# MLA prompt attention: latent-key projections moved to other PSUM banks, one key-weight transpose per head pair, and an earlier start for the next head's queries

A Trainium2 kernel in raw Bass, reviewed for correctness before it was run.

## The reference

~~~python
import math
import jax, jax.numpy as jnp
from jax import lax
import numpy as np
D_MODEL = 1024
BATCH = 1
SEQ = 512
DEPTH = 2
DEC_BATCH = 8
DEC_SEQ = 4
PAST_LEN = 1024
PAGE_SIZE = 128
N_META = 16
N_MIXERS = 2
N_MLA_LAYERS = (DEPTH + 1) // 2
N_LRU_LAYERS = DEPTH // 2
N_HEADS = 16
Q_LORA = 384
KV_LORA = 256
QK_NOPE = 64
QK_ROPE = 32
V_HEAD = 64
ROPE_THETA = 10000.0
ATTN_SCALE = (QK_NOPE + QK_ROPE) ** -0.5
Q_BLOCK = 128
LRU_WIDTH = D_MODEL
LRU_BLOCKS = 8
LRU_BLOCK = LRU_WIDTH // LRU_BLOCKS
CONV_W = 4
LRU_C = 8.0
D_FF = ((8 * D_MODEL + 3 * 256 - 1) // (3 * 256)) * 256
ALPHA = (2 * DEPTH) ** 0.25
BETA = (8 * DEPTH) ** -0.25
NORM_EPS = 1e-5
kernel_name = 'hybrid_mla_rglru_decoder_step'
def layer_norm(x, g, b):
    xf = x.astype(jnp.float32)
    mu = jnp.mean(xf, axis=-1, keepdims=True)
    var = jnp.mean(jnp.square(xf - mu), axis=-1, keepdims=True)
    y = (xf - mu) * lax.rsqrt(var + NORM_EPS) * g.astype(jnp.float32) + b.astype(jnp.float32)
    return y.astype(x.dtype)
def rms_norm(x, g):
    xf = x.astype(jnp.float32)
    y = xf * lax.rsqrt(jnp.mean(jnp.square(xf), axis=-1, keepdims=True) + NORM_EPS) * g.astype(jnp.float32)
    return y.astype(x.dtype)
def rope(x, pos):
    half = QK_ROPE // 2
    freqs = ROPE_THETA ** (-jnp.arange(half, dtype=jnp.float32) / half)
    ang = pos.astype(jnp.float32)[:, None] * freqs[None, :]
    cos, sin = jnp.cos(ang), jnp.sin(ang)
    if x.ndim == 4:
        cos, sin = cos[:, None, :], sin[:, None, :]
    xf = x.astype(jnp.float32)
    x1, x2 = xf[..., :half], xf[..., half:]
    out = jnp.concatenate([x1 * cos - x2 * sin, x2 * cos + x1 * sin], axis=-1)
    return out.astype(x.dtype)
def mla_project(x, pos, w_in, q_norm, w_q_up, kv_norm, w_uk):
    B, L, _ = x.shape
    z = x @ w_in
    cq = rms_norm(z[..., :Q_LORA], q_norm)
    ckv = rms_norm(z[..., Q_LORA:Q_LORA + KV_LORA], kv_norm)
    kr = rope(z[..., Q_LORA + KV_LORA:], pos)
    q = (cq @ w_q_up).reshape(B, L, N_HEADS, QK_NOPE + QK_ROPE)
    q_rope = rope(q[..., QK_NOPE:], pos)
    q_lat = jnp.einsum('blhn,chn->blhc', q[..., :QK_NOPE], w_uk)
    return q_lat, q_rope, ckv, kr
def mla_attend(q_lat, q_rope, c_kv, k_rope, q_pos, k_pos):
    s = (jnp.einsum('bqhc,bkc->bhqk', q_lat, c_kv).astype(jnp.float32)
         + jnp.einsum('bqhr,bkr->bhqk', q_rope, k_rope).astype(jnp.float32)) * ATTN_SCALE
    mask = k_pos[None, :] <= q_pos[:, None]
    p = jax.nn.softmax(jnp.where(mask, s, -jnp.inf), axis=-1)
    return jnp.einsum('bhqk,bkc->bqhc', p.astype(c_kv.dtype), c_kv)
def mla_prompt_attention(q_lat, q_rope, c_kv, k_rope):
    B, L = q_lat.shape[:2]
    n_blk = -(-L // Q_BLOCK)
    pad = n_blk * Q_BLOCK - L
    ql = jnp.pad(q_lat, ((0, 0), (0, pad), (0, 0), (0, 0)))
    qr = jnp.pad(q_rope, ((0, 0), (0, pad), (0, 0), (0, 0)))
    ql = ql.reshape(B, n_blk, Q_BLOCK, N_HEADS, KV_LORA).swapaxes(0, 1)
    qr = qr.reshape(B, n_blk, Q_BLOCK, N_HEADS, QK_ROPE).swapaxes(0, 1)
    qpos = jnp.arange(n_blk * Q_BLOCK).reshape(n_blk, Q_BLOCK)
    kpos = jnp.arange(L)
    o = lax.map(lambda a: mla_attend(a[0], a[1], c_kv, k_rope, a[2], kpos), (ql, qr, qpos))
    return o.swapaxes(0, 1).reshape(B, n_blk * Q_BLOCK, N_HEADS, KV_LORA)[:, :L]
def mla_output(o_lat, w_uv, w_o):
    B, L = o_lat.shape[:2]
    v = jnp.einsum('blhc,chv->blhv', o_lat, w_uv).reshape(B, L, N_HEADS * V_HEAD)
    return v @ w_o
def causal_conv(u, buf, w, b):
    L = u.shape[1]
    padded = jnp.concatenate([buf, u], axis=1)
    out = b + sum(padded[:, j:j + L] * w[j] for j in range(CONV_W))
    return out, padded[:, L:]
def rglru(xc, h0, w_a, b_a, w_i, b_i, lam):
    B, L, W = xc.shape
    xf = xc.astype(jnp.float32)
    xb = xf.reshape(B, L, LRU_BLOCKS, LRU_BLOCK)
    r = jax.nn.sigmoid(jnp.einsum('blnk,nkj->blnj', xb, w_a.astype(jnp.float32)).reshape(B, L, W) + b_a.astype(jnp.float32))
    i = jax.nn.sigmoid(jnp.einsum('blnk,nkj->blnj', xb, w_i.astype(jnp.float32)).reshape(B, L, W) + b_i.astype(jnp.float32))
    log_a = -LRU_C * r * jax.nn.softplus(-lam.astype(jnp.float32))
    a = jnp.exp(log_a)
    u = jnp.sqrt(jnp.maximum(-jnp.expm1(2.0 * log_a), 0.0)) * (i * xf)
    def step(h, au):
        h = au[0] * h + au[1]
        return h, h
    hT, hs = lax.scan(step, h0.astype(jnp.float32), (a.swapaxes(0, 1), u.swapaxes(0, 1)))
    return hs.swapaxes(0, 1), hT
def lru_mixer(x, h0, conv_buf, w_in, conv_w, conv_b, w_a, b_a, w_i, b_i, lam, w_o):
    z = x @ w_in
    xr, g = z[..., :LRU_WIDTH], z[..., LRU_WIDTH:]
    xc, new_buf = causal_conv(xr, conv_buf, conv_w, conv_b)
    hs, hT = rglru(xc, h0, w_a, b_a, w_i, b_i, lam)
    y = (hs.astype(x.dtype) * jax.nn.gelu(g)) @ w_o
    return y, hT.astype(x.dtype), new_buf
def swiglu(x, w_gu, w_down):
    z = x @ w_gu
    return (jax.nn.silu(z[..., :D_FF]) * z[..., D_FF:]) @ w_down
def setup_inputs(seed: int = 0) -> dict:
    key = jax.random.key(seed)
    ks = jax.random.split(key, 40)
    n_pages = PAST_LEN // PAGE_SIZE
    n_pool = (DEC_BATCH * n_pages * 5) // 4
    f32 = jnp.float32
    def nrm(k, shape, s):
        return jax.random.normal(k, shape, f32) * s
    perm = jax.random.permutation(ks[0], n_pool)[:DEC_BATCH * n_pages]
    page_table = perm.reshape(DEC_BATCH, n_pages).astype(jnp.int32)
    a_base = jax.random.uniform(ks[1], (N_LRU_LAYERS, LRU_WIDTH), f32, 0.9, 0.999) ** (1.0 / LRU_C)
    lam = jnp.log(a_base) - jnp.log1p(-a_base)
    return {
        'x_prompt': nrm(ks[2], (BATCH, SEQ, D_MODEL), 1.0),
        'x_sample': nrm(ks[3], (DEC_BATCH, DEC_SEQ, D_MODEL), 1.0),
        'cache_latent': nrm(ks[4], (N_MLA_LAYERS, n_pool, PAGE_SIZE, KV_LORA), 1.0),
        'cache_krope': nrm(ks[5], (N_MLA_LAYERS, n_pool, PAGE_SIZE, QK_ROPE), 1.0),
        'page_table': page_table,
        'state_lru_h': nrm(ks[6], (N_LRU_LAYERS, DEC_BATCH, LRU_WIDTH), 0.5),
        'state_conv': nrm(ks[7], (N_LRU_LAYERS, DEC_BATCH, CONV_W - 1, LRU_WIDTH), 1.0),
        'meta_tokens': nrm(ks[8], (N_META, D_MODEL), 1.0),
        'mla_w_in': nrm(ks[9], (N_MLA_LAYERS, D_MODEL, Q_LORA + KV_LORA + QK_ROPE), D_MODEL ** -0.5),
        'mla_q_norm': 1.0 + nrm(ks[10], (N_MLA_LAYERS, Q_LORA), 0.02),
        'mla_w_q_up': nrm(ks[11], (N_MLA_LAYERS, Q_LORA, N_HEADS * (QK_NOPE + QK_ROPE)), Q_LORA ** -0.5),
        'mla_kv_norm': 1.0 + nrm(ks[12], (N_MLA_LAYERS, KV_LORA), 0.02),
        'mla_w_uk': nrm(ks[13], (N_MLA_LAYERS, KV_LORA, N_HEADS, QK_NOPE), KV_LORA ** -0.5),
        'mla_w_uv': nrm(ks[14], (N_MLA_LAYERS, KV_LORA, N_HEADS, V_HEAD), KV_LORA ** -0.5),
        'mla_w_o': nrm(ks[15], (N_MLA_LAYERS, N_HEADS * V_HEAD, D_MODEL), BETA * (N_HEADS * V_HEAD) ** -0.5),
        'lru_w_in': nrm(ks[16], (N_LRU_LAYERS, D_MODEL, 2 * LRU_WIDTH), D_MODEL ** -0.5),
        'lru_conv_w': nrm(ks[17], (N_LRU_LAYERS, CONV_W, LRU_WIDTH), CONV_W ** -0.5),
        'lru_conv_b': nrm(ks[18], (N_LRU_LAYERS, LRU_WIDTH), 0.02),
        'lru_w_a': nrm(ks[19], (N_LRU_LAYERS, LRU_BLOCKS, LRU_BLOCK, LRU_BLOCK), LRU_BLOCK ** -0.5),
        'lru_b_a': nrm(ks[20], (N_LRU_LAYERS, LRU_WIDTH), 0.02),
        'lru_w_i': nrm(ks[21], (N_LRU_LAYERS, LRU_BLOCKS, LRU_BLOCK, LRU_BLOCK), LRU_BLOCK ** -0.5),
        'lru_b_i': nrm(ks[22], (N_LRU_LAYERS, LRU_WIDTH), 0.02),
        'lru_lambda': lam,
        'lru_w_o': nrm(ks[23], (N_LRU_LAYERS, LRU_WIDTH, D_MODEL), BETA * LRU_WIDTH ** -0.5),
        'ffn_w_gu': nrm(ks[24], (DEPTH, D_MODEL, 2 * D_FF), D_MODEL ** -0.5),
        'ffn_w_down': nrm(ks[25], (DEPTH, D_FF, D_MODEL), BETA * D_FF ** -0.5),
        'ln_g': 1.0 + nrm(ks[26], (DEPTH, 2, D_MODEL), 0.02),
        'ln_b': nrm(ks[27], (DEPTH, 2, D_MODEL), 0.02),
    }
def reference(x_prompt, x_sample, cache_latent, cache_krope, page_table, state_lru_h, state_conv, meta_tokens,
              mla_w_in, mla_q_norm, mla_w_q_up, mla_kv_norm, mla_w_uk, mla_w_uv, mla_w_o,
              lru_w_in, lru_conv_w, lru_conv_b, lru_w_a, lru_b_a, lru_w_i, lru_b_i, lru_lambda, lru_w_o,
              ffn_w_gu, ffn_w_down, ln_g, ln_b):
    Bp = x_prompt.shape[0]
    Bs, T = x_sample.shape[:2]
    past_len = page_table.shape[1] * cache_latent.shape[2]
    meta = jnp.broadcast_to(meta_tokens[None].astype(x_prompt.dtype), (Bp, N_META, D_MODEL))
    xp = jnp.concatenate([meta, x_prompt], axis=1)
    xs = x_sample
    Lp = xp.shape[1]
    pos_p = jnp.arange(Lp)
    pos_s = past_len + jnp.arange(T)
    kpos_s = jnp.arange(past_len + T)
    lat_p, kr_p, lat_s, kr_s = [], [], [], []
    hp_l, cp_l, hs_l, cs_l = [], [], [], []
    for i in range(DEPTH):
        if i % N_MIXERS == 0:
            a = i // N_MIXERS
            ql, qr, c, kr = mla_project(xp, pos_p, mla_w_in[a], mla_q_norm[a], mla_w_q_up[a], mla_kv_norm[a], mla_w_uk[a])
            mp = mla_output(mla_prompt_attention(ql, qr, c, kr), mla_w_uv[a], mla_w_o[a])
            lat_p.append(c)
            kr_p.append(kr)
            ql, qr, c, kr = mla_project(xs, pos_s, mla_w_in[a], mla_q_norm[a], mla_w_q_up[a], mla_kv_norm[a], mla_w_uk[a])
            c_past = cache_latent[a][page_table].reshape(Bs, past_len, KV_LORA)
            kr_past = cache_krope[a][page_table].reshape(Bs, past_len, QK_ROPE)
            c_all = jnp.concatenate([c_past.astype(c.dtype), c], axis=1)
            kr_all = jnp.concatenate([kr_past.astype(kr.dtype), kr], axis=1)
            ms = mla_output(mla_attend(ql, qr, c_all, kr_all, pos_s, kpos_s), mla_w_uv[a], mla_w_o[a])
            lat_s.append(c)
            kr_s.append(kr)
        else:
            b = i // N_MIXERS
            lw = (lru_w_in[b], lru_conv_w[b], lru_conv_b[b], lru_w_a[b], lru_b_a[b], lru_w_i[b], lru_b_i[b], lru_lambda[b], lru_w_o[b])
            h0 = jnp.zeros((Bp, LRU_WIDTH), xp.dtype)
            buf0 = jnp.zeros((Bp, CONV_W - 1, LRU_WIDTH), xp.dtype)
            mp, hT, bufT = lru_mixer(xp, h0, buf0, *lw)
            hp_l.append(hT)
            cp_l.append(bufT)
            ms, hT, bufT = lru_mixer(xs, state_lru_h[b].astype(xs.dtype), state_conv[b].astype(xs.dtype), *lw)
            hs_l.append(hT)
            cs_l.append(bufT)
        xp = layer_norm(ALPHA * xp + mp, ln_g[i, 0], ln_b[i, 0])
        xs = layer_norm(ALPHA * xs + ms, ln_g[i, 0], ln_b[i, 0])
        xp = layer_norm(ALPHA * xp + swiglu(xp, ffn_w_gu[i], ffn_w_down[i]), ln_g[i, 1], ln_b[i, 1])
        xs = layer_norm(ALPHA * xs + swiglu(xs, ffn_w_gu[i], ffn_w_down[i]), ln_g[i, 1], ln_b[i, 1])
    y_prompt = xp[:, N_META:]
    y_sample = xs
    return (y_prompt, y_sample,
            jnp.stack(lat_p), jnp.stack(kr_p), jnp.stack(lat_s), jnp.stack(kr_s),
            jnp.stack(hp_l), jnp.stack(cp_l), jnp.stack(hs_l), jnp.stack(cs_l))
_drawn_inputs = setup_inputs
def setup_inputs(seed=0):
    import zlib
    import numpy as np
    out = dict(_drawn_inputs(seed))
    spreads = {}
    factors = {'cache_latent': 2.924,
     'cache_krope': 5.466,
     'mla_q_norm': 8.0,
     'mla_kv_norm': 2.979,
     'lru_b_a': 8.0,
     'lru_b_i': 7.954}
    for name, (base, spread) in spreads.items():
        noise = np.random.default_rng([zlib.crc32(name.encode()), seed]).standard_normal(out[name].shape)
        drawn = base * np.exp(spread * noise) if base else spread * noise
        out[name] = __import__('jax').numpy.asarray(drawn.astype(out[name].dtype))
    for name, factor in factors.items():
        out[name] = (out[name] * factor).astype(out[name].dtype)
    return out
~~~

## The kernel before

This version passed the check below.

Parts that the change does not touch are left out, as marked.

~~~python
from contextlib import ExitStack
import numpy as np
import concourse.bass as bass
from concourse import mybir
F32 = mybir.dt.float32
F32R = mybir.dt.float32r
BF16 = mybir.dt.bfloat16
I32 = mybir.dt.int32
ALU = mybir.AluOpType
ACT = mybir.ActivationFunctionType
AX = mybir.AxisListType
P = 128
D = 1024
KD = D // P
SEQ, META = 512, 16
NP = SEQ + META
B, TS = 8, 4
NS = B * TS
T = NP + NS
TH = T // 2
HEADS, NOPE, ROPE, VH = 16, 64, 32, 64
QL_R, KV_R = 384, 256
KQ, KC = QL_R // P, KV_R // P
PAST, PAGE = 1024, 128
PAGES = PAST // PAGE
ROWS = HEADS * TS
FF = 2816
FT = FF // P
FH = FT // 2
CONV = 4
ALPHA = (2 * 2) ** 0.25
SCALE = (NOPE + ROPE) ** -0.5
EPS = 1e-5
LRU_C = 8.0
NEG = -1.0e30
PR_AT = (0, 128, 384, 768, 1280, 1808)
XR = T // 5
UP = 3 + NP
UL = UP + B * (3 + TS)
V_G, V_B, V_CW = 0, 32, 64
V_CB, V_BA, V_BI, V_LAM, V_QN, V_KN = 96, 104, 112, 120, 128, 131
NV = 133
C_IN = 0
C_WO = 3
C_FF0 = 7
C_LRU = 37
C_LO = 45
C_FF1 = 49
C_END = 79
W_MAX = FH * 2 * P
W_D = KD * 2 * P
W_LRU = W_D + 2 * P
# ... lines 53 to 59 left out
def chunk_loop(eng, base, n, body, head=0, tail=1):
# ... lines 61 to 71 left out
    for j in range(head + 2 * pairs, n):
        body(base + j, j, (base + j) // 2, (base + j) % 2)
def above_zero(v):
    return not isinstance(v, int) or v > 0
def trunk(nc, x_prompt, x_sample, cache_latent, cache_krope, page_table, state_lru_h, state_conv, meta_tokens,
# ... lines 77 to 81 left out
    N_POOL = cache_latent.shape[1]
    with ExitStack() as ctx:
# ... lines 84 to 116 left out
        LIMIT = nc.sbuf_top
        put = area(reg, LIMIT)
        z = put("z", [P, KQ + KC, T])
        krs = put("krs", [P, T])
        trig = put("trig", [P, T])
        pages = put("pages", [1, B * PAGES], I32)
        wuv = put("wuv", [P, KC, HEADS * VH])
        wq = [put(f"wq{s}", [P, KQ, P]) for s in range(2)]
        wuk = put("wuk", [P, KC, P])
        K = [put(f"K{s}", [P, NP]) for s in range(2)]
        Q = [put(f"Q{s}", [P, T]) for s in range(2)]
        rt = put("rt", [32, 2, T])
        Vs = [put(f"Vs{s}", [P, 5, VH]) for s in range(2)]
        lat = [put(f"lat{s}", [P, KV_R + ROPE]) for s in range(2)]
        cnew = put("cnew", [NS, KV_R + ROPE])
        late_at = reg + 50000
        qlat = put("qlat", [P, KC, B, HEADS, TS])
        qrot = put("qrot", [P, B, HEADS, TS])
        wukT = put("wukT", [NOPE, KV_R])
        mx = put("mx", [P, 2])
        rsum = put("rsum", [P, 4])
        Ctok = [put(f"Ctok{s}", [P, PAGES, KV_R + ROPE]) for s in range(2)]
        put = area(LIMIT - 28672, LIMIT)
        xin = put("xin", [XR, 5, D])
        prow = put("prow", [P, 2, P])
        srow = put("srow", [32, D])
        cst = put("cst", [P, P + B * NS])
        spt = put("spt", [P, 6, KD])
        put = area(ring_at, ring_end)
        zsq = put("zsq", [P, KQ + KC, T])
        put = area(ring_at, ring_end)
        V = put("V", [P, 5, HEADS * VH])
        Pr = [put(f"Pr{s}", [P, PR_AT[5]]) for s in range(2)]
        PT = put("PT", [P, 4, NP])
        PT4 = put("PT4", [META, META])
        put = area(ring_at, ring_end)
        CT = put("CT", [P, KC, PAST])
        CTR = put("CTR", [P, PAST])
# ... lines 155 to 159 left out
        OL = put("OL", [P, KC, HEADS, B, TS])
# ... lines 161 to 170 left out
        U = [put(f"U{s}", [P, UL]) for s in range(2)]
# ... lines 172 to 188 left out
        ps = ctx.enter_context(nc.psum_tensor("ps", [P, 8 * 512], F32))
        def pair(j, lo=0, hi=P):
            return ps[lo:hi, 1024 * j:1024 * j + 1024].rearrange("p (h c) -> p h c", h=2)[:, :, 0:TH]
        def halves(ap):
# ... lines 193 to 195 left out
        def sem(name):
            return ctx.enter_context(nc.semaphore(name))
# ... lines 198 to 236 left out
        FFN = [(C_FF0, 0), (C_FF1, 1)]
        @block.sync
        def _(sp):
# ... lines 240 to 242 left out
            def load(w, cols, c, u):
                slot_free(c)
                K_, W_ = w
# ... lines 246 to 253 left out
            sp.dma_start(xin[NP - 4 * XR:XR, 4, :], x_sample.rearrange("b t d -> (b t) d")).then_inc(in_x[4], 16)
            sp.dma_start(ident[:], c_ident).then_inc(in_id, 16)
            win = mla_w_in[0].rearrange("(k p) n -> p k n", p=P)
            for c in range(2):
# ... lines 258 to 268 left out
            sp.dma_start(cst[:, 0:P], c_mask).then_inc(in_cst, 16)
            sp.dma_start(cst[:, P:P + B * NS], c_smask).then_inc(in_cst, 16)
            sp.dma_start(trig[:], c_trig).then_inc(in_att, 16)
            sp.dma_start(wuv[:], mla_w_uv[0].rearrange("(k p) h v -> p k (h v)", p=P)).then_inc(in_att, 16)
# ... lines 273 to 275 left out
            for d0, s0, n in ((0, 512, 160), (160, 656, 16), (176, 640, 16), (192, 0, 64)):
                sp.dma_start(last[:, :, d0:d0 + n], win[:, :, s0:s0 + n]).then_inc(raw_in[0], 16)
            wo = mla_w_o[0].rearrange("(k p) n -> p k n", p=P)
            for j in range(2):
# ... lines 280 to 283 left out
            for u in range(2):
                sp.dma_start(wq[u][:, :, 0:hw], wqv[:, :, hw * u:hw * u + hw]).then_inc(wq_in[u], 16)
            sp.dma_start(wuk[:], wukv[:, :, 0:P]).then_inc(wuk_in, 16)
            def sample_pages(b, u):
                for n in range(PAGES):
                    page = sp.value_load(pages[0:1, bass.ds(b * PAGES + n, 1)], min_val=0, max_val=N_POOL - 1)
                    sp.dma_start(Ctok[u][:, n:n + 1, 0:KV_R],
                                 cache_latent[0, bass.ds(page, 1)].rearrange("a p c -> p a c")).then_inc(pg_in[u], 16)
                    sp.dma_start(Ctok[u][:, n:n + 1, KV_R:KV_R + ROPE],
                                 cache_krope[0, bass.ds(page, 1)].rearrange("a p c -> p a c")).then_inc(pg_in[u], 16)
            sp.wait_ge(s_xt, KD)
            sp.wait_ge(s_pt_, 2)
            sp.wait_ge(s_stt, 1)
            sp.wait_ge(s_cb, 3)
            sp.wait_ge(s_par, 26)
            sp.wait_ge(in_pg, 16)
            for u in range(2):
                sample_pages(u, u)
            with sp.Fori(0, HEADS // 2 - 1) as i:
                for u in range(2):
                    sp.wait_ge(q_sum, i * 2 + (u + 1))
                    sp.dma_start(wq[u][:, :, 0:hw], wqv[:, :, bass.ds(i * (2 * hw) + (u + 2) * hw, hw)]
                                 ).then_inc(wq_in[u], 16)
                sp.wait_ge(wt_sum, i * 2 + 2)
                sp.dma_start(wuk[:], wukv[:, :, bass.ds(i * P + P, P)]).then_inc(wuk_in, 16)
            with sp.Fori(0, B // 2 - 1) as i:
                for u in range(2):
                    sp.wait_ge(d_o, i * 2 + (u + 1))
                    sample_pages(i * 2 + (u + 2), u)
            for j in range(2, 4):
                load((KD, 256), lambda k0, k1: wo[:, k0:k1, 256 * j:256 * j + 256], C_WO + j, (C_WO + j) % 2)
            def load_gu(layer, half, c, j, q, u):
                gu = ffn_w_gu[layer].rearrange("(k p) n -> p k n", p=P)
                slot_free(c)
                view = raw[u][:, 0:W_D].rearrange("p (k n) -> p k n", k=KD)
                col = j * P + half * FH * P
                for k0, k1 in ((0, 4), (4, 8)):
                    sp.dma_start(view[:, k0:k1, 0:P], gu[:, k0:k1, bass.ds(col, P)]).then_inc(raw_in[u], 16)
                    sp.dma_start(view[:, k0:k1, P:2 * P], gu[:, k0:k1, bass.ds(col + FF, P)]).then_inc(raw_in[u], 16)
            def ffn(base, layer):
# ... lines 324 to 344 left out
            for t in range(5):
# ... lines 346 to 349 left out
                else:
                    sp.dma_start(y_sample.rearrange("b t d -> (b t) d"), yrow[0][0:NS, :]).then_inc(y_out[0], 16)
            sp.wait_ge(y_out[0], 48)
            sp.wait_ge(y_out[1], 32)
        @block.tensor
        def _(pe):
            def dense(jp, u, K_, W_, col, rh, rl, done, first=None):
                hi = wh[u][:, 0:K_ * W_].rearrange("p (k n) -> p k n", k=K_)
                lo = wl[u][:, 0:K_ * W_].rearrange("p (k n) -> p k n", k=K_)
# ... lines 359 to 366 left out
                mm.then_inc(done, 1)
            def chunk(c, u, K_, W_, rh, rl, first=None):
                pe.wait_ge(lo_ok, c + 1)
                if above_zero(c):
# ... lines 371 to 386 left out
            pe.wait_ge(in_par, 144)
            pe.transpose(ps[:, 0:96], prow[0:96, 0, :], ident[0:96, 0:96]).then_inc(s_pt_, 1)
            pe.transpose(ps[:, 96:NV], prow[0:NV - 96, 1, :], ident[0:NV - 96, 0:NV - 96]).then_inc(s_pt_, 1)
            pe.wait_ge(s_xe, 6)
            pe.wait_ge(in_st, 32)
# ... lines 392 to 402 left out
            for jp, tiles, o in ((2, range(KQ), 1), (3, range(KQ, KQ + KC), 2)):
# ... lines 404 to 408 left out
                mm.then_inc(s_zms, 1)
            pe.wait_ge(s_z, KQ + KC)
            pe.wait_ge(s_kr, 4)
            for t in range(6):
# ... lines 413 to 418 left out
                pe.transpose(ps[0:n, bank + KV_R:bank + KV_R + ROPE], krs[64:96, t0:t0 + n],
                             ident[64:96, 64:96]).then_inc(s_lt, 1)
            pe.wait_ge(in_att, 32)
            g = 0
            for kt in range(5):
                n = P if kt < 4 else META
                for h in range(2):
                    if g >= 6:
                        pe.wait_ge(s_ve if g % 2 == 0 else s_vd, (g - 6) // 2 + 1)
                    bank = 512 * (2 + g % 6)
                    for k in range(KC):
                        mm = pe.matmul(ps[0:n, bank:bank + 512], z[:, KQ + k, kt * P:kt * P + n],
                                       wuv[:, k, h * 512:(h + 1) * 512], start=(k == 0), stop=(k == KC - 1))
                    mm.then_inc(s_v, 1)
                    g += 1
            def keys(p):
                pe.wait_ge(wuk_in, (p + 1) * 16)
                for h in range(2):
                    for k in range(KC):
                        mm = pe.matmul(ps[:, 512 * h:512 * h + NP // 2], wuk[:, k, :],
                                       z[:, KQ + k, h * (NP // 2):(h + 1) * (NP // 2)], start=(k == 0), stop=(k == KC - 1))
                mm.then_inc(k_sum, 1)
            def queries(h, u, n):
                if n == 0:
                    pe.wait_ge(wq_sw, h * 2 + 2)
                for k in range(KQ):
                    mm = pe.matmul(ps[:, 512 * n:512 * n + TH], wq[u][:, k, :], z[:, k, n * TH:(n + 1) * TH],
                                   start=(k == 0), stop=(k == KQ - 1))
                if n == 1:
                    mm.then_inc(q_sum, 1)
            def scores(h, u, i):
                n = P if i < 4 else META
                bank = 512 * (2 + i % 2)
                if above_zero(h * 5 + (0, 0, 1, 2, 4)[i]):
                    pe.wait_ge(sc_exp, h * 5 + (0, 0, 1, 2, 4)[i])
# ... lines 454 to 458 left out
                else:
                    pe.matmul(ps[0:n, 1024:1536], q, K[u][:, 0:512], start=True, stop=True)
                    pe.matmul(ps[0:n, 1536:1536 + n], q, K[u][:, 512:NP], start=True, stop=False)
                    mm = pe.matmul(ps[0:n, 1536:1536 + n], identb[0:n, 0:n], maskb[0:n, 0:n], start=False, stop=True)
                mm.then_inc(sc_sum, 1)
            def turn(h, u, i):
                n = P if i < 4 else META
# ... lines 466 to 476 left out
            def outputs(h, u):
                pe.wait_ge(pt_rd, h * 6 + 6)
                pe.wait_ge(v_cp, h * 2 + 2)
                if above_zero(h):
                    pe.wait_ge(o_lo, h)
                hp = NP // 2
                for j in range(5):
# ... lines 484 to 489 left out
                        at = 512 * (6 + half) + q0 - half * hp
                        mm = pe.matmul(ps[64 * u:64 * u + VH, at:at + q1 - q0], Vs[u][0:kk, j, :],
                                       PT[:, j, q0:q1] if j < 4 else PT4[:],
                                       start=(j == 0), stop=(j == 4 or (half == 0 and j == 2)))
                mm.then_inc(o_sum, 1)
            def head(p, u, first=False):
                h, v = p * 2 + u, 1 - u
                last = isinstance(h, int) and h == HEADS - 1
                if u == 0:
                    pe.wait_ge(k_act, p + 1)
                    pe.wait_ge(k_dve, p + 1)
                pe.wait_ge(q_act, h + 1)
                pe.wait_ge(q_dve, h + 1)
                for i in range(5):
                    scores(h, u, i)
                    if i == 4 and u == 1 and not last:
                        pe.wait_ge(ql_rd, h + 1)
                        keys(p + 1)
                    if not first:
                        turn(h - 1, v, i)
                    if i == 1:
                        for k in range(KC):
                            mm = pe.transpose(ps[0:NOPE, k * P:(k + 1) * P], wuk[:, k, 64 * u:64 * u + 64], ident[:])
                        mm.then_inc(wt_sum, 1)
                    if i == 3:
                        pe.wait_ge(wt_rd, h + 1)
                        for k in range(KC):
                            mm = pe.matmul(ps[:, 512 + NS * k:512 + NS * (k + 1)], wukT[:, k * P:(k + 1) * P],
                                           Q[u][0:NOPE, NP:T], start=True, stop=True)
                        mm.then_inc(ql_sum, 1)
                if not last:
                    if u == 1:
                        pe.wait_ge(k_act, p + 2)
                        pe.wait_ge(k_dve, p + 2)
                    else:
                        pe.wait_ge(ql_rd, h + 1)
                    for n in range(2):
                        queries(h + 1, v, n)
                if not first:
                    outputs(h - 1, v)
            pe.wait_ge(s_lte, 6)
            keys(0)
            pe.wait_ge(k_act, 1)
            pe.wait_ge(k_dve, 1)
            for n in range(2):
                queries(0, 0, n)
            pe.wait_ge(s_ve, 5)
            pe.wait_ge(s_vd, 5)
            pe.wait_ge(s_kp2, 2)
            pe.wait_ge(s_cb, 3)
            head(0, 0, True)
            with pe.Fori(0, HEADS // 2 - 1) as i:
                head(i, 1)
                head(i + 1, 0)
            head(HEADS // 2 - 1, 1)
            for i in range(5):
                turn(HEADS - 1, 1, i)
            outputs(HEADS - 1, 1)
            def fill(b, u):
                for f in range(6):
                    if f == 0:
                        pe.wait_ge(pg_in[u], (b // 2 + 1) * 256 if isinstance(b, int) else b[1] * 256 + 256)
                    n = b if isinstance(b, int) else b[0]
                    if f < 2:
# ... lines 554 to 569 left out
            def sample(b, u, nxt):
# ... lines 571 to 591 left out
                for k in range(PAGES):
                    m = P if k == 0 else ROWS
                    pe.transpose(ps[:, 3072 + ROWS * k:3072 + ROWS * k + m], Ps[0:m, k * P:(k + 1) * P],
                                 ident[0:m, 0:m])
                pe.transpose(ps[0:NS, 3584:3584 + ROWS], Ps[0:ROWS, PAST:PAST + NS], ident[0:ROWS, 0:ROWS]).then_inc(d_pt, 1)
                pe.wait_ge(d_pa, b + 1)
                pe.wait_ge(d_pd, b + 1)
# ... lines 599 to 606 left out
                mm.then_inc(d_o, 1)
            pe.wait_ge(o_lo, HEADS)
            fill(0, 0)
            with pe.Fori(0, B // 2 - 1) as i:
# ... lines 611 to 687 left out
        def _(act):
            def split(c, q, u, w):
                act.wait_ge(raw_in[u], q * 64 + 64)
                if above_zero(c - 1):
                    act.wait_ge(t1_ok, c - 1)
                act.activation(wh[u][:, 0:w], raw[u][:, 0:w], ACT.Copy).then_inc(hi_ok, 1)
            def split_next(c, q, u, w):
                if isinstance(c, int):
# ... lines 696 to 698 left out
            for k in range(KD):
                act.wait_ge(s_xe, k + 1)
                act.activation(xh[:, k, :], xT[:, k, :], ACT.Copy).then_inc(s_xh0, 1)
            split(0, 0, 0, W_D)
            act.wait_ge(s_par, 2)
            act.activation(spt[:, 1, :], spt[:, 0, :], ACT.Exp).then_inc(s_parA, 1)
            for c in range(3):
                if c < 2:
                    split_next(c, 0, 0, 0)
                act.wait_ge(t0_ok, c + 1)
                act.activation(halves(z[:, 2 * c, :]), pair(0), ACT.Copy).then_inc(f0_ok, 1)
            act.wait_ge(t1_ok, 3)
            for n in range(KQ + KC):
# ... lines 712 to 718 left out
            for t in range(6):
# ... lines 720 to 724 left out
                act.activation(dst[0:n, :], ps[0:n, 512 * (t % 2):512 * (t % 2) + KV_R + ROPE],
                               ACT.Copy).then_inc(s_lte, 1)
            for g in range(0, 10, 2):
                kt, h = g // 2, g % 2
                n = P if kt < 4 else META
                act.wait_ge(s_v, g + 1)
                bank = 512 * (2 + g % 6)
                act.activation(V[0:n, kt, h * 512:(h + 1) * 512], ps[0:n, bank:bank + 512], ACT.Copy).then_inc(s_ve, 1)
            def exp(h, u, i):
                n = P if i < 4 else META
                w = P * i + n
                act.wait_ge(sc_max, h * 5 + (i + 1))
                act.activation(Pr[u][0:n, PR_AT[i]:PR_AT[i] + w], ps[0:n, 512 * (2 + i % 2):512 * (2 + i % 2) + w],
                               ACT.Exp, bias=mx[0:n, i % 2:i % 2 + 1],
                               accum_out=rsum[0:n, i % 2:i % 2 + 1]).then_inc(sc_exp, 1)
            def read_pt(h, i):
                n = P if i < 4 else META
                m = min(i + 1, 4)
                bank = 512 * (4 + i % 2)
                act.wait_ge(pt_sum, h * 5 + (i + 1))
                act.activation(PT[:, 0:m, P * i:P * i + n],
                               ps[:, bank:bank + m * n].rearrange("p (j q) -> p j q", j=m), ACT.Copy).then_inc(pt_rd, 1)
                if i == 4:
                    act.activation(PT4[:], ps[0:META, bank + 4 * n:bank + 5 * n], ACT.Copy).then_inc(pt_rd, 1)
            def read_k(p):
                act.wait_ge(k_sum, p + 1)
                act.activation(K[0][0:NOPE, :].rearrange("p (h c) -> p h c", h=2), pair(0, 0, 64)[:, :, 0:NP // 2],
                               ACT.Copy).then_inc(k_act, 1)
            def read_q(h, u):
                act.wait_ge(q_sum, h + 1)
                if above_zero(h - 1):
                    act.wait_ge(q_rot, h - 1)
                act.activation(halves(Q[u][0:NOPE, :]), pair(0, 0, 64), ACT.Copy, scale=SCALE).then_inc(q_act, 1)
            def outputs_hi(h, p, u):
                act.wait_ge(o_sum, h + 1)
                dst = xh[64 * u:64 * u + 64, bass.ds(p, 1), 0:NP].rearrange("p a (h c) -> p (a h) c", h=2)
                act.activation(dst, pair(3, 64 * u, 64 * u + 64)[:, :, 0:NP // 2], ACT.Copy).then_inc(o_hi, 1)
            def head(p, u, first=False):
                h, v = p * 2 + u, 1 - u
                last = isinstance(h, int) and h == HEADS - 1
                for i in range(5):
                    exp(h, u, i)
                    if i == 4 and u == 1 and not last:
                        read_k(p + 1)
                    if not first:
                        read_pt(h - 1, i)
                    if i == 1:
                        act.wait_ge(wt_sum, h + 1)
                        act.activation(wukT[:], ps[0:NOPE, 0:KV_R], ACT.Copy).then_inc(wt_rd, 1)
                if not last:
                    read_q(h + 1, v)
                if not first:
                    outputs_hi(h - 1, p + (u - 1), v)
            read_k(0)
            read_q(0, 0)
            head(0, 0, True)
            with act.Fori(0, HEADS // 2 - 1) as i:
                head(i, 1)
                head(i + 1, 0)
            head(HEADS // 2 - 1, 1)
            for i in range(5):
                read_pt(HEADS - 1, i)
            outputs_hi(HEADS - 1, HEADS // 2 - 1, 1)
            def fills(b):
                for n, f in enumerate((0, 2, 4, 5)):
                    act.wait_ge(d_fill, b * 6 + (f + 1))
                    bank = 512 * (4 + f % 2)
                    dst = CT[:, f // 2, 0:512] if f < 4 else CTR[64:96, 512 * (f % 2):512 * (f % 2) + 512]
                    act.activation(dst, ps[0:dst.shape[0], bank:bank + 512], ACT.Copy).then_inc(d_fa, 1)
            def sample(b, u, last):
                act.wait_ge(d_max, b + 1)
                act.activation(Ps[0:ROWS, :], ps[0:ROWS, 0:PAST + NS], ACT.Exp, bias=mx[0:ROWS, 0:1],
# ... lines 797 to 799 left out
                act.wait_ge(d_pt, b + 1)
                act.activation(PTs[:].rearrange("p j r -> p (j r)"), ps[:, 3072:3584], ACT.Copy).then_inc(d_pa, 1)
                act.wait_ge(d_o, b + 1)
                act.activation(OL[:, 0, :, bass.ds(b, 1), :].rearrange("p h a t -> p h (a t)"),
                               ps[:, 1536:1536 + ROWS].rearrange("p (h t) -> p h t", t=TS), ACT.Copy).then_inc(d_oa, 1)
            fills(0)
            with act.Fori(0, B // 2 - 1) as i:
# ... lines 807 to 810 left out
            act.wait_ge(d_v, 1)
            act.activation(xh[:, :, NP:T], ps[:, 0:KD * NS].rearrange("p (k t) -> p k t", k=KD), ACT.Copy).then_inc(d_vh, 1)
            split(C_WO, C_WO // 2, C_WO % 2, W_D)
            chunk_loop(act, C_WO, 4, lambda c, j, q, u: split_next(c, q, u, W_D))
            def norm(n, final=False):
# ... lines 816 to 822 left out
                for k in range(KD):
                    act.wait_ge(n_t, KD * n + k + 1)
                    bias = vec[:, V_B + KD * n + k:V_B + KD * n + k + 1]
                    dst = xT if final else xh
                    act.activation(dst[:, k, :], xT[:, k, :], ACT.Identity, bias=bias).then_inc(n_hi, 1)
            def up(base, layer, half, c, j, q, u):
                split_next(c, q, u, W_D)
                act.wait_ge(t0_ok, c + 1)
                act.activation(halves(sg[u][:]), pair(0), ACT.Silu).then_inc(f0_ok, 1)
                act.wait_ge(f1_ok, c + 1)
                act.activation(hh[:, bass.ds(j, 1), :].rearrange("p a t -> p (a t)"), ht[u][:], ACT.Copy).then_inc(m_h, 1)
            def ffn(base, layer):
                for half in range(2):
# ... lines 836 to 846 left out
            def tail_y(j, u):
                act.wait_ge(r_y, j * 2 + 2)
                act.activation(yh[:, bass.ds(j, 1), :].rearrange("p a t -> p (a t)"), gel[u][:], ACT.Copy).then_inc(r_yh, 1)
            def col(t, n, j):
                return t[:, bass.ds(j + n, 1)]
            def lru(c, j, q, u):
# ... lines 853 to 859 left out
                act.activation(U[u][:, UP:UL].rearrange("p (b s) -> p b s", b=B)[:, :, 3:7],
                               ps[:, 512 + NP - TH:512 + TH].rearrange("p (b s) -> p b s", b=B),
                               ACT.Copy).then_inc(f0_ok, 1)
                act.wait_ge(f0_ok, c + 1)
                act.wait_ge(r_pad, j + 1)
# ... lines 865 to 873 left out
                act.activation(xch[:, NP:T].rearrange("p (b s) -> p b s", b=B),
                               samples_of(xc), ACT.Copy).then_inc(r_xh, 1)
                act.wait_ge(r_g, j + 1)
                if above_zero(j - 1):
                    act.wait_ge(r_yl, j - 1)
                act.activation(halves(gel[u][:]), pair(1), ACT.Gelu_apprx_tanh).then_inc(f1_ok, 1)
                if above_zero(j):
                    tail_y(j - 1, 1 - u)
# ... lines 882 to 893 left out
            act.wait_ge(r_t, 1)
            act.activation(hrow[:, 0:512], ps[0:36, 2048:2560], ACT.Copy).then_inc(r_te, 1)
            chunk_loop(act, C_LO, 4, lambda c, j, q, u: split_next(c, q, u, W_D))
            norm(2)
            ffn(*FFN[1])
            norm(3, True)
            for t in range(5):
# ... lines 901 to 904 left out
                act.activation(yrow[t % 2][0:n, 0:512], ps[0:n, 1024 * (t % 2):1024 * (t % 2) + 512],
                               ACT.Copy).then_inc(y_a, 1)
        @block.vector
        def _(dve):
# ... lines 909 to 934 left out
            steps = [0]
            def step(ins):
                steps[0] += 1
                ins.then_inc(s_par, 1)
                dve.wait_ge(s_par, steps[0])
            lam = vec[:, V_LAM:V_LAM + KD]
# ... lines 941 to 960 left out
            for c in range(3):
# ... lines 962 to 964 left out
                if c < 2:
                    dve.tensor_copy(halves(z[:, 2 * c + 1, :]), pair(1)).then_inc(f1_ok, 1)
            dve.wait_ge(in_att, 32)
            dve.tensor_tensor(halves(rt[:, 0, :]), pair(1, 0, 32), halves(trig[0:32, :]), ALU.mult).then_inc(s_kr, 1)
            dve.tensor_tensor(halves(rt[:, 1, :]), pair(1, 32, 64), halves(trig[32:64, :]), ALU.mult).then_inc(f1_ok, 1)
            dve.wait_ge(f1_ok, 3)
            dve.wait_ge(s_kr, 1)
            for r in (64, 96):
                dve.tensor_tensor(krs[r:r + 32, :], rt[:, 0, :], rt[:, 1, :], ALU.add).then_inc(s_kr, 1)
            for n in range(2):
                dve.wait_ge(s_zms, n + 1)
                dve.tensor_scalar(halves(stat[:, n, :]), pair(2 + n), EPS, None, ALU.add).then_inc(s_zeps, 1)
            for n in range(2):
                dve.wait_ge(s_zroot, n + 1)
# ... lines 979 to 991 left out
            def top_score(h, i):
                n = P if i < 4 else META
                w = P * i + n
                dve.wait_ge(sc_sum, h * 5 + (i + 1))
                dve.tensor_reduce(mx[0:n, i % 2:i % 2 + 1], ps[0:n, 512 * (2 + i % 2):512 * (2 + i % 2) + w], AX.X,
                                  ALU.max, negate=True).then_inc(sc_max, 1)
            def normalise(h, u, i):
                n = P if i < 4 else META
                w = P * i + n
                dve.wait_ge(sc_exp, h * 5 + (i + 1))
                dve.reciprocal(rsum[0:n, 2 + i % 2:3 + i % 2], rsum[0:n, i % 2:i % 2 + 1]).then_inc(sc_inv, 1)
                dve.wait_ge(sc_inv, h * 5 + (i + 1))
                p = Pr[u][0:n, PR_AT[i]:PR_AT[i] + w]
                dve.tensor_scalar(p, p, rsum[0:n, 2 + i % 2:3 + i % 2], None, ALU.mult).then_inc(sc_nrm, 1)
            def read_k(p):
                dve.wait_ge(k_sum, p + 1)
                dve.tensor_copy(K[1][0:NOPE, :].rearrange("p (h c) -> p h c", h=2),
                                pair(0, 64, P)[:, :, 0:NP // 2]).then_inc(k_dve, 1)
            def read_q(h, u):
                dve.wait_ge(q_sum, h + 1)
                if above_zero(h - 1):
                    dve.wait_ge(q_rot, h - 1)
                dve.tensor_tensor(halves(Q[u][64:P, :]), pair(0, 64, P), halves(trig[64:P, :]), ALU.mult).then_inc(q_dve, 1)
            def outputs_lo(h, p, u):
                dve.wait_ge(o_hi, h + 1)
                rows = slice(64 * u, 64 * u + 64)
                dst = xl[rows, bass.ds(p, 1), 0:NP].rearrange("p a (h c) -> p (a h) c", h=2)
                hi = xh[rows, bass.ds(p, 1), 0:NP].rearrange("p a (h c) -> p (a h) c", h=2)
                dve.tensor_tensor(dst, pair(3, 64 * u, 64 * u + 64)[:, :, 0:NP // 2], hi.bitcast(F32),
                                  ALU.subtract).then_inc(o_lo, 1)
            def head(p, u, first=False):
                h, v = p * 2 + u, 1 - u
                last = isinstance(h, int) and h == HEADS - 1
                for i in range(5):
                    top_score(h, i)
                    if i >= 1:
                        normalise(h, u, i - 1)
                dve.wait_ge(ql_sum, h + 1)
                for k in range(KC):
                    dst = qlat[:, k, :, bass.ds(h, 1), :].rearrange("p b a t -> p b (a t)")
                    ins = dve.tensor_copy(dst, ps[:, 512 + NS * k:512 + NS * (k + 1)].rearrange("p (b t) -> p b t", t=TS))
                ins.then_inc(ql_rd, 1)
                if u == 1 and not last:
                    read_k(p + 1)
                normalise(h, u, 4)
                if not last:
                    read_q(h + 1, v)
                if not first:
                    outputs_lo(h - 1, p + (u - 1), v)
            for u in range(2):
                dve.memset(Pr[u][:, PR_AT[4]:PR_AT[5]], 0.0)
            read_k(0)
            read_q(0, 0)
            head(0, 0, True)
            with dve.Fori(0, HEADS // 2 - 1) as i:
                head(i, 1)
                head(i + 1, 0)
            head(HEADS // 2 - 1, 1)
            outputs_lo(HEADS - 1, HEADS // 2 - 1, 1)
            def fills(b):
                for n, f in enumerate((1, 3, 4, 5)):
                    dve.wait_ge(d_fill, b * 6 + (f + 1))
                    if f >= 4:
                        dve.wait_ge(d_fa, b * 4 + (f - 1))
                    bank = 512 * (4 + f % 2)
                    dst = CT[:, f // 2, 512:1024] if f < 4 else CTR[96:P, 512 * (f % 2):512 * (f % 2) + 512]
                    dve.tensor_copy(dst, ps[0:dst.shape[0], bank:bank + 512]).then_inc(d_fd, 1)
            def sample(b, u, last):
                dve.wait_ge(d_s, b + 1)
                dve.tensor_reduce(mx[0:ROWS, 0:1], ps[0:ROWS, 0:PAST + NS], AX.X, ALU.max, negate=True).then_inc(d_max, 1)
                dve.wait_ge(d_exp, b + 1)
                dve.reciprocal(rsum[0:ROWS, 2:3], rsum[0:ROWS, 0:1]).then_inc(d_inv, 1)
# ... lines 1064 to 1067 left out
                dve.wait_ge(d_pt, b + 1)
                dve.tensor_copy(PTn[:], ps[0:NS, 3584:3584 + ROWS]).then_inc(d_pd, 1)
                dve.wait_ge(d_o, b + 1)
                dve.tensor_copy(OL[:, 1, :, bass.ds(b, 1), :].rearrange("p h a t -> p h (a t)"),
                                ps[:, 3712:3712 + ROWS].rearrange("p (h t) -> p h t", t=TS)).then_inc(d_od, 1)
            dve.memset(Ps[64:P, 0:P], 0.0)
            fills(0)
# ... lines 1075 to 1083 left out
            def residual(c, j, u, w, scale):
                if not (isinstance(c, int) and c + 1 == C_END):
                    split_next(c, u, w)
                for s, (done, free) in enumerate(((t0_ok, f0_ok), (t1_ok, f1_ok))):
# ... lines 1088 to 1091 left out
                    else:
                        ins = dve.tensor_tensor(x, x, pair(s), ALU.add)
                    ins.then_inc(free, 1)
            chunk_loop(dve, C_WO, 4, lambda c, j, q, u: residual(c, j, u, W_D, True))
            def norm(n, final=False):
                dve.wait_ge(n_mean, n + 1)
                for k in range(KD):
                    dve.tensor_tensor(halves(xT[:, k, :]), halves(xT[:, k, :]), pair(2), ALU.subtract).then_inc(n_dev, 1)
                dve.wait_ge(n_var, KD * (n + 1))
                dve.tensor_scalar(halves(stat[:, 0, :]), pair(3), EPS, None, ALU.add).then_inc(n_eps, 1)
                dve.wait_ge(n_root, n + 1)
                dve.reciprocal(stat[:, 0, :], stat[:, 1, :]).then_inc(n_inv, 1)
# ... lines 1104 to 1114 left out
            def up(layer, half, c, j, q, u):
                split_next(c, u, W_D)
                dve.wait_ge(f0_ok, c + 1)
                dve.wait_ge(t1_ok, c + 1)
                dve.tensor_tensor(halves(ht[u][:]), halves(sg[u][:]), pair(1), ALU.mult).then_inc(f1_ok, 1)
                dve.wait_ge(m_h, j + (layer * 2 + half) * FH + 1)
                row = lambda t: t[:, bass.ds(j, 1), :].rearrange("p a t -> p (a t)")
# ... lines 1122 to 1135 left out
            def tail(j, u):
# ... lines 1137 to 1148 left out
                g = gel[u][:, NP:T].rearrange("p (b s) -> p b s", b=B)
                dve.tensor_tensor(g, h2[:, :, 1:TS + 1], g, ALU.mult).then_inc(r_y, 1)
            def tail_y(j, u):
                dve.wait_ge(r_yh, j + 1)
# ... lines 1153 to 1203 left out
        def _(pool):
            pool.wait_ge(in_cst, 32)
            pool.wait_ge(in_id, 16)
            pool.tensor_copy(identb[:], ident[:]).then_inc(s_cb, 1)
            pool.tensor_copy(maskb[:], cst[:, 0:P]).then_inc(s_cb, 1)
            pool.tensor_copy(smaskb[:].rearrange("r b s -> r (b s)"), cst[:, P:P + B * NS]).then_inc(s_cb, 1)
            pool.wait_ge(s_kr, 3)
            pool.wait_ge(s_cb, 3)
            for s in range(2):
                pool.tensor_copy(K[s][64:P, :], krs[64:P, 0:NP]).then_inc(s_kp2, 1)
            for t in range(6):
# ... lines 1215 to 1219 left out
                else:
                    src, s, n = cnew, 2, NS
                    a, b = latent_sample[0].rearrange("b t c -> (b t) c"), krope_sample[0].rearrange("b t c -> (b t) c")
                pool.dma_start(a, src[0:n, 0:KV_R]).then_inc(s_lout[s], 16)
                pool.dma_start(b, src[0:n, KV_R:KV_R + ROPE]).then_inc(s_lout[s], 16)
            def swap(u):
# ... lines 1226 to 1329 left out
def constants():
    half = ROPE // 2
    freqs = np.float32(10000.0) ** (-np.arange(half, dtype=np.float32) / np.float32(half))
    pos = np.concatenate([np.arange(NP), np.tile(PAST + np.arange(TS), B)]).astype(np.float32)
# ... lines 1334 to 1345 left out
_INS = ["x_prompt", "x_sample", "cache_latent", "cache_krope", "page_table", "state_lru_h", "state_conv",
# ... lines 1347 to 1349 left out
_OUTS = [(1, SEQ, D), (B, TS, D), (1, 1, NP, KV_R), (1, 1, NP, ROPE), (1, B, TS, KV_R), (1, B, TS, ROPE),
         (1, 1, D), (1, 1, CONV - 1, D), (1, B, D), (1, B, CONV - 1, D)]
def kernel(**inputs):
# ... lines 1353 to 1360 left out
    for name, a in arrays.items():
        args.append(nc.dram_tensor(name, a.shape, mybir.dt.from_np(a.dtype), kind="ExternalInput").ap())
    for i, shape in enumerate(_OUTS):
        args.append(nc.dram_tensor(f"out_{i}", shape, F32, kind="ExternalOutput").ap())
# ... lines 1365 to 1368 left out
~~~

## The change

The rewrite shortens the tensor engine's waits in the prompt attention loop. The next pair's keys are projected into banks 6 and 7, between two uses by the head outputs, so banks 0 and 1 stay free for queries and absorbed latent queries. Both halves of a pair's `wuk` are transposed at once into two `wukT` buffers, which frees `wuk` a head earlier and lets its reload start sooner. The first half of the next head's queries is issued inside the score loop, and the vector engine evacuates the absorbed queries earlier.

~~~diff
--- before.py
+++ after.py
@@ -131,9 +131,9 @@
         cnew = put("cnew", [NS, KV_R + ROPE])
         late_at = reg + 50000
         qlat = put("qlat", [P, KC, B, HEADS, TS])
         qrot = put("qrot", [P, B, HEADS, TS])
-        wukT = put("wukT", [NOPE, KV_R])
+        wukT = [put(f"wukT{s}", [NOPE, KV_R]) for s in range(2)]
         mx = put("mx", [P, 2])
         rsum = put("rsum", [P, 4])
         Ctok = [put(f"Ctok{s}", [P, PAGES, KV_R + ROPE]) for s in range(2)]
         put = area(LIMIT - 28672, LIMIT)
@@ -300,13 +300,14 @@
             for u in range(2):
                 sample_pages(u, u)
             with sp.Fori(0, HEADS // 2 - 1) as i:
                 for u in range(2):
+                    if u == 0:
+                        sp.wait_ge(wt_sum, i + 1)
+                        sp.dma_start(wuk[:], wukv[:, :, bass.ds(i * P + P, P)]).then_inc(wuk_in, 16)
                     sp.wait_ge(q_sum, i * 2 + (u + 1))
                     sp.dma_start(wq[u][:, :, 0:hw], wqv[:, :, bass.ds(i * (2 * hw) + (u + 2) * hw, hw)]
                                  ).then_inc(wq_in[u], 16)
-                sp.wait_ge(wt_sum, i * 2 + 2)
-                sp.dma_start(wuk[:], wukv[:, :, bass.ds(i * P + P, P)]).then_inc(wuk_in, 16)
             with sp.Fori(0, B // 2 - 1) as i:
                 for u in range(2):
                     sp.wait_ge(d_o, i * 2 + (u + 1))
                     sample_pages(i * 2 + (u + 2), u)
@@ -432,11 +433,13 @@
                     mm.then_inc(s_v, 1)
                     g += 1
             def keys(p):
                 pe.wait_ge(wuk_in, (p + 1) * 16)
+                if above_zero(p):
+                    pe.wait_ge(o_lo, (p - 1) * 2)
                 for h in range(2):
                     for k in range(KC):
-                        mm = pe.matmul(ps[:, 512 * h:512 * h + NP // 2], wuk[:, k, :],
+                        mm = pe.matmul(ps[:, 512 * (6 + h):512 * (6 + h) + NP // 2], wuk[:, k, :],
                                        z[:, KQ + k, h * (NP // 2):(h + 1) * (NP // 2)], start=(k == 0), stop=(k == KC - 1))
                 mm.then_inc(k_sum, 1)
             def queries(h, u, n):
                 if n == 0:
@@ -501,41 +504,38 @@
                 pe.wait_ge(q_act, h + 1)
                 pe.wait_ge(q_dve, h + 1)
                 for i in range(5):
                     scores(h, u, i)
-                    if i == 4 and u == 1 and not last:
-                        pe.wait_ge(ql_rd, h + 1)
-                        keys(p + 1)
                     if not first:
                         turn(h - 1, v, i)
-                    if i == 1:
+                    if i == 0 and u == 0:
                         for k in range(KC):
-                            mm = pe.transpose(ps[0:NOPE, k * P:(k + 1) * P], wuk[:, k, 64 * u:64 * u + 64], ident[:])
+                            mm = pe.transpose(ps[:, k * P:(k + 1) * P], wuk[:, k, :], ident[:])
                         mm.then_inc(wt_sum, 1)
-                    if i == 3:
-                        pe.wait_ge(wt_rd, h + 1)
+                    if i == 1 and u == 1 and not last:
+                        keys(p + 1)
+                    if i == 2:
+                        pe.wait_ge(wt_rd, p + 1)
                         for k in range(KC):
-                            mm = pe.matmul(ps[:, 512 + NS * k:512 + NS * (k + 1)], wukT[:, k * P:(k + 1) * P],
+                            mm = pe.matmul(ps[:, 512 + NS * k:512 + NS * (k + 1)], wukT[u][:, k * P:(k + 1) * P],
                                            Q[u][0:NOPE, NP:T], start=True, stop=True)
                         mm.then_inc(ql_sum, 1)
+                    if i == 3 and not last:
+                        queries(h + 1, v, 0)
                 if not last:
-                    if u == 1:
+                    pe.wait_ge(ql_rd, h + 1)
+                    queries(h + 1, v, 1)
+                if not first:
+                    if u == 1 and not last:
                         pe.wait_ge(k_act, p + 2)
                         pe.wait_ge(k_dve, p + 2)
-                    else:
-                        pe.wait_ge(ql_rd, h + 1)
-                    for n in range(2):
-                        queries(h + 1, v, n)
-                if not first:
                     outputs(h - 1, v)
             pe.wait_ge(s_lte, 6)
-            keys(0)
-            pe.wait_ge(k_act, 1)
-            pe.wait_ge(k_dve, 1)
             for n in range(2):
                 queries(0, 0, n)
             pe.wait_ge(s_ve, 5)
             pe.wait_ge(s_vd, 5)
+            keys(0)
             pe.wait_ge(s_kp2, 2)
             pe.wait_ge(s_cb, 3)
             head(0, 0, True)
             with pe.Fori(0, HEADS // 2 - 1) as i:
@@ -747,9 +747,9 @@
                 if i == 4:
                     act.activation(PT4[:], ps[0:META, bank + 4 * n:bank + 5 * n], ACT.Copy).then_inc(pt_rd, 1)
             def read_k(p):
                 act.wait_ge(k_sum, p + 1)
-                act.activation(K[0][0:NOPE, :].rearrange("p (h c) -> p h c", h=2), pair(0, 0, 64)[:, :, 0:NP // 2],
+                act.activation(K[0][0:NOPE, :].rearrange("p (h c) -> p h c", h=2), pair(3, 0, 64)[:, :, 0:NP // 2],
                                ACT.Copy).then_inc(k_act, 1)
             def read_q(h, u):
                 act.wait_ge(q_sum, h + 1)
                 if above_zero(h - 1):
@@ -764,20 +764,23 @@
                 last = isinstance(h, int) and h == HEADS - 1
                 for i in range(5):
                     exp(h, u, i)
                     if i == 4 and u == 1 and not last:
+                        act.wait_ge(sc_sum, h * 5 + 5)
                         read_k(p + 1)
                     if not first:
                         read_pt(h - 1, i)
-                    if i == 1:
-                        act.wait_ge(wt_sum, h + 1)
-                        act.activation(wukT[:], ps[0:NOPE, 0:KV_R], ACT.Copy).then_inc(wt_rd, 1)
+                    if i == 0 and u == 0:
+                        act.wait_ge(wt_sum, p + 1)
+                        for s in range(2):
+                            ins = act.activation(wukT[s][:], ps[64 * s:64 * s + 64, 0:KV_R], ACT.Copy)
+                        ins.then_inc(wt_rd, 1)
                 if not last:
                     read_q(h + 1, v)
                 if not first:
                     outputs_hi(h - 1, p + (u - 1), v)
+            read_q(0, 0)
             read_k(0)
-            read_q(0, 0)
             head(0, 0, True)
             with act.Fori(0, HEADS // 2 - 1) as i:
                 head(i, 1)
                 head(i + 1, 0)
@@ -1005,9 +1008,9 @@
                 dve.tensor_scalar(p, p, rsum[0:n, 2 + i % 2:3 + i % 2], None, ALU.mult).then_inc(sc_nrm, 1)
             def read_k(p):
                 dve.wait_ge(k_sum, p + 1)
                 dve.tensor_copy(K[1][0:NOPE, :].rearrange("p (h c) -> p h c", h=2),
-                                pair(0, 64, P)[:, :, 0:NP // 2]).then_inc(k_dve, 1)
+                                pair(3, 64, P)[:, :, 0:NP // 2]).then_inc(k_dve, 1)
             def read_q(h, u):
                 dve.wait_ge(q_sum, h + 1)
                 if above_zero(h - 1):
                     dve.wait_ge(q_rot, h - 1)
@@ -1025,13 +1028,15 @@
                 for i in range(5):
                     top_score(h, i)
                     if i >= 1:
                         normalise(h, u, i - 1)
-                dve.wait_ge(ql_sum, h + 1)
-                for k in range(KC):
-                    dst = qlat[:, k, :, bass.ds(h, 1), :].rearrange("p b a t -> p b (a t)")
-                    ins = dve.tensor_copy(dst, ps[:, 512 + NS * k:512 + NS * (k + 1)].rearrange("p (b t) -> p b t", t=TS))
-                ins.then_inc(ql_rd, 1)
+                    if i == 2:
+                        dve.wait_ge(ql_sum, h + 1)
+                        for k in range(KC):
+                            dst = qlat[:, k, :, bass.ds(h, 1), :].rearrange("p b a t -> p b (a t)")
+                            src = ps[:, 512 + NS * k:512 + NS * (k + 1)].rearrange("p (b t) -> p b t", t=TS)
+                            ins = dve.tensor_copy(dst, src)
+                        ins.then_inc(ql_rd, 1)
                 if u == 1 and not last:
                     read_k(p + 1)
                 normalise(h, u, 4)
                 if not last:
@@ -1039,10 +1044,10 @@
                 if not first:
                     outputs_lo(h - 1, p + (u - 1), v)
             for u in range(2):
                 dve.memset(Pr[u][:, PR_AT[4]:PR_AT[5]], 0.0)
+            read_q(0, 0)
             read_k(0)
-            read_q(0, 0)
             head(0, 0, True)
             with dve.Fori(0, HEADS // 2 - 1) as i:
                 head(i, 1)
                 head(i + 1, 0)
~~~

## The check

The check is the build for the chip, then a run in the instruction-level simulator with its race detector on. The run must end, and the outputs must be finite and agree with the reference within bounds. The ways it can end:

A. it passes
B. a data race: two accesses to the same memory (SBUF, PSUM or DRAM) that nothing orders, a PSUM bank conflict among them
C. a semaphore race: a wait that different increments can meet, or an increment or clear that is not ordered with a wait and can change what the wait sees
D. deadlock or hang: instructions wait on each other for ever, whether the build finds the cycle, the simulator stops, or the run times out
E. NaN or inf turns up in an output or on the way
F. wrong values: finite, but they differ from the reference by more than the check allows
G. a read of memory that was never written or still holds another tile's data, or an access out of bounds
H. the build refuses the kernel: no space, an operand or instruction that the hardware rules do not allow, or a check of the builder such as low-precision accumulation
I. the chip stops the program with an error

## The review, before the run

**Banks 6 and 7 (highest risk).** They now hold keys and head outputs.
- `keys(p+1)` runs in `head(p, 1)` at `i == 1`. The last earlier output there is `outputs(2p-1)`, at the end of `head(p, 0)`.
- Its readers are finished when `o_lo` is 2p. `keys` waits `(p - 1) * 2` with its own p one larger, which is exactly 2p. `outputs_lo` itself waits on `o_hi`, so the ACT read is covered.
- The earlier `keys(p)` was read before `head(p, 0)` began, through `k_act` and `k_dve`.
- `outputs(2p)` overwrites the keys only after `pe.wait_ge(k_act, p + 2)` and the `k_dve` wait.
- `keys(0)` moved below the `s_ve` and `s_vd` waits, so the V blocks in these banks are evacuated.
- No output accumulation group is open when `keys` starts.
- ACT reads partitions 0–63 and DVE reads 64–127, the same split as before in banks 0 and 1.

**K buffers.** `k_sum` no longer implies that this head's scores are done.
- K[1], used by the odd head until `i == 4`, is written by DVE. DVE reaches `read_k` after `top_score(h, 4)`, which waited for `sc_sum` 5h+5.
- K[0] was last read by the even head, earlier in PE order. ACT waits on `sc_sum` as well.

**Banks 0 and 1.**
- The transposes fill bank 0 columns 0–255 after `q_act` and `q_dve` at head start.
- Queries n=0 (bank 0, `i == 3`) come after `wt_rd >= p + 1` at `i == 2`.
- The latent queries use bank 1 columns 0–63. Queries n=1 wait for `ql_rd >= h + 1`.
- `queries(0, 0, n)` still follows `s_lte` 6.

**wuk and wukT.**
- `wt_sum` and `wt_rd` now step once per pair. SP waits i+1, ACT p+1 and PE p+1.
- `keys(p)` precedes the pair's transpose in PE order, so `wt_sum` p+1 frees `wuk` completely. The next keys wait for `wuk_in` 16(p+2). Seven loop trips load pairs 1 to 7, and only one `wuk` load is in flight at a time.
- The full transpose puts column 64u+n of `wuk` on partition 64u+n. ACT moves 64–127 to 0–63, and ACT already shifts partitions for `CTR`.
- Overwriting `wukT` is safe: `wt_sum` follows the previous pair's products in PE order.

**Deadlock.**
- In `head(p, 1)`, keys need SP trip p. Earlier trips need `q_sum` up to 2p, reached in head 2p−2. Trip p needs `wt_sum` p+1, reached in `head(p, 0)`. SP issues the `wuk` load before waiting for `q_sum` 2p+1.
- The wq load for head 2p+2 waits for `wt_sum` p+1 and `q_sum` 2p+1, both met before `head(p, 1)` reaches `i == 3`.
- DVE's new stop at `i == 2` needs PE scores 2, turn 2 and `wt_rd`. Within this head's DVE and ACT work, those depend only on `top_score` 0 and ACT work that precedes it.
- PE reaches keys at `i == 1` before ACT's `read_k` at `i == 4`.
- The Pool code behind `wq_sw` is not shown. Queries still precede `outputs(h-1)`, so a Pool wait on `o_sum` gains no new cycle.

**First and last heads.** `head(0, 0, True)` has no outputs, and its keys are in place. The last head skips keys and queries. The sample phase waits for `o_lo` HEADS, which DVE reaches after the last latent copy.

**Space.** The second `wukT` adds 1024 bytes per partition. By the visible sizes `Ctok` now ends near reg + 74 KB. The activations and weight ring suggest reg near 132 KB. Against the roughly 208 KiB the Trainium skill page "SBUF — State Buffer" gives as usable, several kilobytes remain. Shifted tiles overlap early staging, but SP still waits for its readers before filling `Ctok`, and the other writers follow PE.

**Numerics.** The products and sums are the same; only their order in time changes.

**Least trusted place:** the shared use of banks 6 and 7 around `keys(p + 1)`, with the unseen Pool ordering and the space left above `Ctok` next.

A 87%, B 4%, C 1%, D 3%, E 0.5%, F 1.5%, G 0.5%, H 2%, I 0.5%

Forecast: A.

## The result

The version passed the check.

## An earlier try

An earlier version of this change deadlocked:

~~~text
DeadlockException: Deadlock detected!
simulate(): machine quiescent with 26 timeline(s) still parked — deadlock:
  core 0 I-2125: parked on DeviceAcquire { device: Engine { engine: PE, component: WAIT_STAGE }, role: OTHER, parts: DeviceParts { mask: 65535, mode: 0 } }
  core 0 I-2125: parked on SemWait { wait: SyncWait { sync_type: semaphore, id: 171, ant_name: Some("o_lo"), wait_mode: sem_ge_reg, wait_value: None, wait_reg: Some("PE_tmp_2122") }, receive_overhead_ns: 29 }
  core 0 I-2126: parked on DeviceAcquire { device: Engine { engine: PE, component: WAIT_STAGE }, role: OTHER, parts: DeviceParts { mask: 65535, mode: 0 } }
  core 0 I-2127: parked on DeviceAcquire { device: Engine { engine: PE, component: WAIT_STAGE }, role: OTHER, parts: DeviceParts { mask: 65535, mode: 0 } }
  core 0 I-2128: parked on DeviceAcquire { device: Engine { engine: PE, component: WAIT_STAGE }, role: OTHER, parts: DeviceParts { mask: 65535, mode: 0 } }
  core 0 I-2130: parked on DeviceAcquire { device: Engine { engine: PE, component: WAIT_STAGE }, role: OTHER, parts: DeviceParts { mask: 65535, mode: 0 } }
[cut]
~~~

From that version to this one:

~~~diff
--- before.py
+++ after.py
@@ -429,19 +429,19 @@
                     bank = 512 * (2 + g % 6)
                     for k in range(KC):
                         mm = pe.matmul(ps[0:n, bank:bank + 512], z[:, KQ + k, kt * P:kt * P + n],
                                        wuv[:, k, h * 512:(h + 1) * 512], start=(k == 0), stop=(k == KC - 1))
                     mm.then_inc(s_v, 1)
                     g += 1
             def keys(p):
                 pe.wait_ge(wuk_in, (p + 1) * 16)
                 if above_zero(p):
-                    pe.wait_ge(o_lo, p * 2 - 1)
+                    pe.wait_ge(o_lo, (p - 1) * 2)
                 for h in range(2):
                     for k in range(KC):
                         mm = pe.matmul(ps[:, 512 * (6 + h):512 * (6 + h) + NP // 2], wuk[:, k, :],
                                        z[:, KQ + k, h * (NP // 2):(h + 1) * (NP // 2)], start=(k == 0), stop=(k == KC - 1))
                 mm.then_inc(k_sum, 1)
             def queries(h, u, n):
                 if n == 0:
                     pe.wait_ge(wq_sw, h * 2 + 2)
                 for k in range(KQ):
~~~

## Which parts matter

Each of these was run through the same check:

- the change without its part at lines 1009 to 1044 (from `pair(0, 64, P)[:, :, 0:NP // 2]).then_inc(k_dve, 1)`) of the kernel before: failed with a data race ("PsumBankConflict: PSUM bank conflict (core 0): PE WRITE(ps) and the earlier DVE READ(ps) both use PSUM bank 1, partitions 64-95, and nothing orders them: the earlier instruction is DVE instruction #117 and engine PE is only synchronized with DVE instructions through #116. Two engines may not access one 2048-byte PSUM bank within the same 32-partition quadrant at the same time, reads included and whether or not their bytes overlap (here partitions 64-127 on DVE and 0-127 on PE): the bank is one single-ported RAM per partition and the hardware does not arb")

## Why

**Banks 6 and 7: last outputs against next keys.** `keys(p + 1)` is called at `i == 1` of `head(p, 1)`. `outputs(h - 1, v)` stands at the end of each head after the first. When `keys(p + 1)` comes up, PE has issued outputs 0 to 2p−1, so `o_lo` can reach 2p.

With its argument one larger, `pe.wait_ge(o_lo, (p - 1) * 2)` asks for exactly 2p. That is the increment of `outputs_lo(2p - 1)`. That instruction waits on `o_hi`, so the ACT read of the same banks is covered too.

The earlier try decides how tight this is. It had `pe.wait_ge(o_lo, p * 2 - 1)`, which in this place asks for 2p+1. The missing increment follows `outputs(2p)`, which stands after the loop over `i` in the same `head(p, 1)`. In code order the PE wait comes first and the matmuls it needs come later in the same PE stream.

Counted out, the first trip (`i` = 0) calls `keys(1)` and asks for 1, while `outputs(0)` has not been issued. The tool shows PE parked on `o_lo` in `sem_ge_reg` mode. That line was the only difference, and the repaired value passes. A value one lower would let PE write keys while DVE may still be reading outputs 2p−1; no other printed wait is seen to cover that read (not run).

**Banks 6 and 7: keys against next outputs.** `outputs(2p)` overwrites the keys only after `pe.wait_ge(k_act, p + 2)` and `pe.wait_ge(k_dve, p + 2)`. These waits moved from before the queries to before the outputs, along with the buffer they protect.

**Banks 0 and 1.** Queries n=0 write bank 0 at `i == 3`. The transposes there have been read, because `pe.wait_ge(wt_rd, p + 1)` stands at `i == 2`. Queries n=1 write bank 1 after `pe.wait_ge(ql_rd, h + 1)`. It does not cover DVE's `read_k`, which follows the `ql_rd` increment in DVE order, so the new order depends on `read_k` no longer reading bank 1.

The run without the DVE part bears this out. There DVE still reads keys through `pair(0, 64, P)`, after the `ql_rd` increment. The tool reports a PE write and a DVE read of bank 1, with PE synchronised one DVE instruction short. This fits the pair `queries(h + 1, v, 1)` and `read_k`, but the message does not name the source lines. The run removed the bank change, the earlier latent copy and the start order together, so it does not weigh them singly.

**K[1].** `keys(p + 1)` now finishes before scores 2 to 4 of the odd head, so `k_sum` alone no longer frees K[1]. DVE reaches `read_k(p + 1)` only after `top_score(h, 4)`, which waits for `sc_sum` 5h+5. For K[0], PE order puts the even head's scores before the keys.

**wuk and wukT.** There is one `wt_sum` step per pair, and SP waits `i + 1`. The transpose of pair i follows `keys(i)` in PE order, so the reload cannot overtake either reader. Leaving `i * 2 + 2` would have hung: trip 0 would need `wt_sum` 2 from `head(1, 0)`. PE cannot get there before `keys(1)`, which needs that same load (not run). ACT overwrites `wukT` only after `wt_sum`, which follows the previous pair's products in PE order.

**Not settled.** The Pool code behind `wq_sw`, the body of `turn` and the value of `reg` are left out. That they fit rests on the passing run. Whether the new order is faster is not shown.

## On a chip

No run on a chip is shown, so both the speed of the new order and ACT's move of PSUM partitions 64–127 into `wukT[1]` at partitions 0–63 are unproven there. For the move, the printed ACT code offers as precedent the existing copies from PSUM partitions 0–31 into `CTR[64:96, ...]`. The PSUM page of the Trainium skill says a bank collision raises an error and can spoil data; the simulator's conflict check reported none for this version.

## The review in hindsight

The forecast was right. The deciding step was the count for `keys`: the last earlier output "is `outputs(2p-1)`", finished "when `o_lo` is 2p", and the wait asks for "exactly 2p". The earlier try confirms that one more would have hung.

There is one real gap. Under banks 0 and 1 the review says "Queries n=1 wait for `ql_rd >= h + 1`" and stops. It does not say that this wait leaves out `read_k`, which stands after the `ql_rd` increment in DVE order, and so depends on `read_k` having left bank 1. The run without the DVE part fails in that bank. The order of the latent copy and `read_k` in DVE's `head` showed the dependence before any run.

"several kilobytes remain" was an estimate from sizes that are not all printed. The passing run shows that the layout was accepted, not how much space is left.

## What to carry to other kernels

When a shared PSUM bank gains a new writer in the middle of a loop body, count how many reader increments can exist at that point in the writer's own program order. Check that the wait covers every reader of the last earlier contents, on every engine, and needs no increment that depends on the writer's own later work. One more hung the earlier try, because PE waited for its own later matmuls. When an engine's reads move to another bank, list every wait that used to cover those reads, and check what the remaining waits assume; the run without the DVE part, in which DVE's key reads stayed in the old banks, ended in a PSUM bank conflict.
